# A change to a kernel

A Trainium2 kernel in raw Bass. Each change is traced through the code before it is run; then its result is given, and at the end why.

## The inputs

From the reference program:

~~~python
D_MODEL = 1024
BATCH = 1
SEQ = 256
DEPTH = 2
DEC_BATCH = 8
DEC_SEQ = 8
PAST_LEN = 256
PAGE_SIZE = 128
MIX_W = D_MODEL // 2
HG_DK = 128
HG_HEADS = MIX_W // HG_DK
HG_DV = MIX_W // HG_HEADS
HG_CHUNK = 64
NSA_HD = 64
NSA_HEADS = MIX_W // NSA_HD
NSA_KV_HEADS = 2
NSA_GROUP = NSA_HEADS // NSA_KV_HEADS
KV_W = NSA_KV_HEADS * NSA_HD
CMP_BLOCK = 32
CMP_STRIDE = 16
SLC_BLOCK = 64
TOP_N = 16
WINDOW = 512
WIN_QBLOCK = 128
SLC_QBLOCK = 64
ROPE_THETA = 500000.0
ROPE_DIM = NSA_HD // 4
D_FF = ((8 * D_MODEL // 3) + 127) // 128 * 128
CONV_W = 3
N_BRANCH = 2
NORM_EPS = 1e-6
NEG_INF = -1e30
LB_FLOOR = 1e-30
FORCE_SCORE = 1e9
IN_SIZES = (MIX_W, MIX_W, MIX_W, MIX_W, MIX_W, KV_W, KV_W, KV_W, KV_W, KV_W, KV_W, 3 * NSA_HEADS, N_BRANCH * D_MODEL)
kernel_name = 'hgrn2_nsa_convffn_hybrid_step'
~~~

The reference program's inputs, by name, type and shape:

~~~text
x_prompt: float32 [1, 256, 1024]
x_sample: float32 [8, 8, 1024]
cache_cmp_kv: float32 [2, 20, 128, 2, 2, 64]
cache_slc_kv: float32 [2, 20, 128, 2, 2, 64]
cache_win_kv: float32 [2, 8, 256, 2, 2, 64]
state_hgrn: float32 [2, 8, 4, 128, 128]
state_conv: float32 [2, 8, 2, 2816]
page_table: int32 [8, 2]
norm_mix: float32 [2, 1024]
w_in: float32 [2, 1024, 5400]
hg_lower: float32 [2, 512]
hg_norm: float32 [2, 128]
cmp_pe: float32 [2, 2, 32, 64]
cmp_w1: float32 [2, 2, 32, 64, 64]
cmp_w2: float32 [2, 2, 64, 64]
w_branch: float32 [2, 2, 512, 1024]
w_out: float32 [2, 1024, 1024]
norm_ffn: float32 [2, 1024]
w_gate_up: float32 [2, 1024, 5632]
conv_w: float32 [2, 3, 2816]
conv_b: float32 [2, 2816]
w_down: float32 [2, 2816, 1024]
norm_final: float32 [1024]
~~~

## The kernel

This version passes the check below. Parts that the changes do not touch are left out, as marked.

~~~python
from contextlib import ExitStack
import concourse.bass as bass
from concourse import mybir
F32 = mybir.dt.float32
I32 = mybir.dt.int32
ALU = mybir.AluOpType
ACT = mybir.ActivationFunctionType
AX = mybir.AxisListType
P = 128
D, DEPTH, SEQ, NSEQ, STEPS, PAST = 1024, 2, 256, 8, 8, 256
PAGE, NPAGE, POOLN = 128, 2, 20
MIX, HH, HD = 512, 4, 128
NH, KVH, GRP, ND = 8, 2, 4, 64
KD = D // P
SMP = NSEQ * STEPS
T = SEQ + SMP
DFF = 2816
NJ = DFF // P
JPB = 2
NCB = 15
NCS = NSEQ + 1
CHUNK = 64
NEG = -1e30
EPS = 1e-6
SCALE = ND ** -0.5
DIN = 5400
C_HQ, C_HF, C_HI, C_HG, C_NQ, C_KC, C_KS, C_GT, C_MG = 0, 512, 1024, 1536, 2048, 2560, 2816, 3328, 3352
TM = [P, P, SMP]
LEVELS = [0, 1, 2, 4, 8, 16, 32]
SLOT = 4096
NSLOT = 4
MGB = 6
DOWN = [[6, 6, 5, 5], [8, 8, 6]]
BLOCKS = (["par", "cmp", "w_kvc", "w_kvn", "w_nq", "w_hf", "w_hq", "w_cmp", "w_hi", "w_hg", "kv0", "kv1", "mg0", "mg1",
           "st0", "st1", "br0", "mg2", "br1", "mg3", "wo0", "wo1"] + [f"ff{n}" for n in range(NJ // JPB)]
          + [f"dn{mh}_{n}" for mh in range(2) for n in range(len(DOWN[mh]))])
NBLK = len(BLOCKS)
assert NBLK % NSLOT == 0
BNO = {b: n for n, b in enumerate(BLOCKS)}
DMAS = {b: 1 for b in BLOCKS}
DMAS.update(par=7, cmp=2 * NSEQ, w_kvc=2, w_cmp=4, kv0=4 * NPAGE + 4, kv1=4 * NPAGE + 4, st0=2, st1=2, br0=3,
            br1=3)
for _n in range(4):
    DMAS[f"mg{_n}"] = 2
for _n in range(NJ // JPB):
    DMAS[f"ff{_n}"] = 2
SLOT_TOTAL = [16 * sum(DMAS[b] for b in BLOCKS[s::NSLOT]) for s in range(NSLOT)]
LANDED = {b: 16 * sum(DMAS[c] for c in BLOCKS[n % NSLOT:n + 1:NSLOT]) for b, n in BNO.items()}
LAST_USE = {"par": "cst", "w_kvc": "kvc2", "w_kvn": "kvn2", "w_nq": "nq3", "w_hf": "hf3",
            "w_hq": "hq3", "w_cmp": "vc2", "w_hi": "hi2", "kv0": "ov5", "kv1": "ov7", "w_hg": "hg3"}
LAST_USE.update({f"mg{n}": f"mgb{2 * n + 1}" for n in range(4)})
LAST_USE.update({f"{b}{n}": f"{u}{4 * n + 3}" for b, u in (("br", "brb"), ("wo", "wo")) for n in range(2)})
LAST_USE.update({f"ff{n}": f"u{JPB * n + JPB - 1}" for n in range(NJ // JPB)})
LAST_USE.update({f"dn{mh}_{len(DOWN[mh]) - 1}": f"dn{mh}_3" for mh in range(2)})
UNITS = [(i, g) for i in range(2) for g in range(KVH)]
def mm_plan():
    out = [(f"kvc{i}", "A") for i in range(3)] + [(f"kvn{i}", "A") for i in range(3)]
    out += [(f"nq{m}", "A") for m in range(4)] + [(f"hf{h}", "A") for h in range(HH)]
    out += [(f"hq{h}", "V") for h in range(HH)] + [(f"hi{i}", "A") for i in range(3)]
    out += [(f"hg{h}", "V") for h in range(HH)]
    for m in range(KD):
        out += [(f"mga{m}", "A"), (f"mgb{m}", "A")]
    out += [(f"wo{m}", "V") for m in range(KD)]
    for j in range(NJ):
        out += [(f"g{j}", "A"), (f"u{j}", "V")]
    return out + [(f"dn0_{m}", "V") for m in range(4)]
# ... lines 67 to 94 left out
def level_plan(k):
    return [(f"lv{k}", "V")] + ([(f"lvs{k}", "V")] if LEVELS[k] < STEPS else [])
MM_PLAN, AX_PLAN = mm_plan(), ax_plan()
class Banks:
    def __init__(self, plan, banks, full, emptied):
        self.no = {name: n for n, (name, _) in enumerate(plan)}
        self.plan, self.banks, self.full, self.emptied = plan, banks, full, emptied
    def bank(self, name):
        return self.banks[self.no[name] % len(self.banks)]
    def filled(self, name):
        return self.full, self.no[name] + 1
    def emptied_at(self, name):
        n = self.no[name]
        who = self.plan[n][1]
        return self.emptied[who], sum(1 for _, e in self.plan[:n + 1] if e == who)
    def vacant(self, name):
        n = self.no[name] - len(self.banks)
        return self.emptied_at(self.plan[n][0]) if n >= 0 else None
class Steps:
    def __init__(self, eng):
        self.eng, self.count, self.last = eng, {}, None
    def up(self, sem):
        self.count[sem.name] = self.count.get(sem.name, 0) + 1
        self.last = (sem, self.count[sem.name])
        return sem, 1
    def settled(self):
        return self.last
CONST = {}
# ... lines 123 to 128 left out
NCONST = _at
def hybrid_step(nc, x_prompt, x_sample, cache_cmp, cache_slc, cache_win, state_hgrn, state_conv, page_table, norm_mix,
# ... lines 131 to 134 left out
    with ctx:
        def sb(name, cols, dt=F32):
            return ctx.enter_context(nc.sbuf_tensor(name, [P, cols], dt))
        def sem(name):
            return ctx.enter_context(nc.semaphore(name))
        ring = sb("ring", NSLOT * SLOT)
        xT = sb("xT", KD * T)[:, :].rearrange("p (k t) -> p k t", k=KD)
        hT = sb("hT", KD * T)[:, :].rearrange("p (k t) -> p k t", k=KD)
        cst_all = sb("consts", NCONST)
        mixb = sb("mixb", 14592)
        attb = sb("attb", 4608)
        kvb = sb("kvb", 2 * 4 * PAST)
        kvT = kvb[:, :].rearrange("p (w b t) -> p w b t", w=2, b=4)
        qT = sb("qT", 4 * T)[:, :].rearrange("p (m t) -> p m t", m=4)
        qS = sb("qS", NSEQ * GRP * STEPS)[:, :].rearrange("p (b r s) -> p b r s", b=NSEQ, r=GRP)
        ctok = sb("ctok", 3 * 256)[:, :].rearrange("p (i c) -> p i c", i=3)
        stok = sb("stok", 3 * 512)[:, :].rearrange("p (i c) -> p i c", i=3)
        ktn = sb("ktn", 2 * T)[:, :].rearrange("p (w t) -> p w t", w=2)
        vc = sb("vc", NCS * 2 * ND)[:, :].rearrange("p (s g d) -> p s g d", s=NCS, g=2)
        kcT = sb("kcT", NCS * NCB)[:, :].rearrange("p (s n) -> p s n", s=NCS)
        oN = sb("oN", 4 * T)[:, :].rearrange("p (m t) -> p m t", m=4)
        gts = sb("gts", 3 * 24)[:, :].rearrange("p (i c) -> p i c", i=3)
        gsel = sb("gsel", 12)[:, :].rearrange("p (h c) -> p h c", h=2)
        gtmp = sb("gtmp", 24)
        prm = sb("prm", 160)
        cstT = sb("cstT", NJ * 16)[:, :].rearrange("p (j c) -> p j c", j=NJ)
        glast = kvb[:, 512:512 + NJ * 18].rearrange("p (j c) -> p j c", j=NJ)
# ... lines 162 to 164 left out
        rs = kvb[:, 0:T]
# ... lines 166 to 174 left out
        def con(name, rows=P):
            a, b = CONST[name]
            return cst_all[0:rows, a:b]
        ident, ones = con("ident"), con("ones")
        def part(buf, at, cols):
            return buf[:, at:at + cols]
        def heads(at):
            return part(mixb, at, HH * T).rearrange("p (h t) -> p h t", h=HH)
# ... lines 183 to 191 left out
        sP = part(mixb, 11520, 4 * 512).rearrange("p (c h v) -> p c h v", c=4, h=HH)
        vX = part(mixb, 13568, NSEQ * P).rearrange("p (b v) -> p b v", b=NSEQ)
        sq = part(mixb, 0, KD * T).rearrange("p (k t) -> p k t", k=KD)
        act = part(mixb, 0, NJ * T).rearrange("p (j t) -> p j t", j=NJ)
        xin = part(mixb, 4096, 3 * D).rearrange("p (i c) -> p i c", i=3)
        yout = part(mixb, 4096, 3 * D).rearrange("p (i c) -> p i c", i=3)
        cmpT = attb[:, :].rearrange("p (v g s t) -> p v g s t", v=2, g=2, s=NCS)
# ... lines 199 to 210 left out
        GX = SEQ + 2 + NSEQ * (STEPS + 2)
        gext = [part(attb, GX * n, GX) for n in range(2)]
        cvt = [part(attb, 680 + T * n, T) for n in range(2)]
        cvo = part(attb, 1320, DFF)
        S1 = CHUNK
        def slot(b):
            s = BNO[b] % NSLOT
            return ring[:, s * SLOT:(s + 1) * SLOT]
        def kt_of(b, n, width):
            return slot(b)[:, 0:n * width].rearrange("p (k c) -> p k c", k=n)
        mmb = [ctx.enter_context(nc.psum_tensor(f"mm{n}", [P, 512], F32)) for n in range(4)]
        axb = [ctx.enter_context(nc.psum_tensor(f"ax{n}", [P, 512], F32)) for n in range(4)]
        landed = [sem(f"ring_landed{s}") for s in range(NSLOT)]
        arrived, cleared = sem("arrived"), sem("cleared")
        spare = sem("spare")
        consts_in, copied = sem("consts_in"), sem("window_copied")
        first = {}
        def lsem(name):
            s = sem(name)
            first.setdefault("range", []).append(s)
            return s
        down_read = lsem("down_block_read")
        stored = lsem("outputs_stored")
        state_stored = [lsem("state_stored0"), lsem("state_stored1")]
        mm_full, mm_act, mm_dve = lsem("mm_full"), lsem("mm_emptied_by_act"), lsem("mm_emptied_by_dve")
        ax_full, ax_act, ax_dve = lsem("ax_full"), lsem("ax_emptied_by_act"), lsem("ax_emptied_by_dve")
        dve_step, act_step, pool_step = lsem("dve_step"), lsem("act_step"), lsem("pool_step")
        squares_dve, squares_act, rs_ready, h_ready = (lsem("squares_dve"), lsem("squares_act"), lsem("rs_ready"),
                                                       lsem("h_ready"))
        x_ready = lsem("x_ready")
# ... lines 241 to 253 left out
        pre_ready, tap_ready, conv_ready, gelu_ready, act_ready = (lsem("prefix_ready"), lsem("tap_ready"),
                                                                   lsem("conv_ready"), lsem("gelu_ready"),
                                                                   lsem("act_ready"))
        glast_ready, cvo_ready, xin_in, y_ready = lsem("glast_ready"), lsem("cvo_ready"), lsem("x_in"), lsem("y_ready")
        reset = first["range"]
        nums = sorted(s.num for s in reset)
        assert nums == list(range(nums[0], nums[0] + len(nums)))
        MM = Banks(MM_PLAN, mmb, mm_full, {"A": mm_act, "V": mm_dve})
        AXR = Banks(AX_PLAN, axb, ax_full, {"A": ax_act, "V": ax_dve})
        NSTORE_LAYER = 2 + 3 + 3 + 1 + 2
        def landed_at(b, l):
            return landed[BNO[b] % NSLOT], l * SLOT_TOTAL[BNO[b] % NSLOT] + LANDED[b]
        def depart(eng, l):
            eng.sem_inc(arrived, 1)
            eng.wait_ge(cleared, l + 1)
        block = ctx.enter_context(nc.Block())
        @block.sync
        def _(sp):
            def ld(b, out, in_):
                sp.dma_start(out, in_).then_inc(landed[BNO[b] % NSLOT], 16)
            def page(n, lay):
                pg = sp.value_load(pages[0:1, n:n + 1], min_val=0, max_val=POOLN - 1)
                return lay * POOLN + pg
            def lay1(x, lay):
                return x[bass.DynSlice(lay, 1)] if not isinstance(lay, int) else x[lay:lay + 1]
            def load(b, lay):
# ... lines 280 to 338 left out
                else:
# ... lines 340 to 345 left out
                    if b == "w_kvc":
                        ld(b, v[:, :, 256:280], lay1(w, lay)[:, :, C_GT:C_GT + 24].rearrange(
                            "o (k p) c -> p (o k) c", p=P))
            def store(out, in_, s=stored):
                sp.dma_start(out, in_).then_inc(s, 16)
            def flat3(x, lay):
                return lay1(x, lay).rearrange("o b s v g d -> (o b s) (v g d)")
            def stores_before(b, lay):
# ... lines 354 to 358 left out
                                "o (a t) v g d -> (o a) (t v g d)", a=8)).then_inc(copied, 16)
                if b == "w_hi":
                    sp.wait_ge(mm_act, 3)
                    store(lay1(cmp_p, lay).rearrange("o b (p a) v g d -> (o b p) a (v g d)", a=2), ctok[:, 0:2, :])
                    store(flat3(cmp_s, lay), ctok[0:SMP, 2, :])
                    sp.wait_ge(k_roped, 3)
                    for w, (op, os) in enumerate(((slc_p, slc_s), (win_p, None))):
                        store(lay1(op, lay).rearrange("o b (i p) v g d -> (o b p) i (v g d)", p=P),
                              stok[:, 0:2, 256 * w:256 * w + 256])
                        if os is not None:
                            store(flat3(os, lay), stok[0:SMP, 2, 256 * w:256 * w + 256])
                    store(lay1(win_s, lay)[:, :, PAST - STEPS:PAST].rearrange("o b s v g d -> (o b) s (v g d)"),
                          stok[0:SMP, 2, 256:512])
                if b == BLOCKS[-1]:
                    sp.wait_ge(cvo_ready, 6)
                    store(lay1(cv_p, lay).rearrange("o b w c -> (o b w) c"), cvo[0:2, :])
                    store(lay1(cv_s, lay).rearrange("o b w c -> (o b w) c"), cvo[2:18, :])
                if b == "st0":
                    sp.wait_ge(s_ready, 4)
                    store(lay1(hg_p, lay).rearrange("o b h p v -> p (o b h) v"), sP[:, 3])
                if b in ("st0", "st1"):
                    n = int(b[2])
                    v = slot(b)[:, 0:2048].rearrange("p (h b v) -> p h b v", h=2, b=NSEQ)
                    for h in range(2):
                        sp.wait_ge(sn_ready, 2 * n + h + 1)
                        store(lay1(hg_s, lay)[:, :, 2 * n + h].rearrange("o b p v -> p (o b) v"), v[:, h],
                              state_stored[n])
# ... lines 386 to 395 left out
            def clear(l):
                sp.wait_ge(arrived, 4 * (l + 1))
                sp.sem_inc(spare, 1)
                sp.sem_clear(range(nums[0], nums[-1] + 1))
                sp.sem_inc(cleared, 1)
            def layer(lay, last):
                for n, b in enumerate(BLOCKS):
                    stores_before(b, lay)
                    if n + NSLOT < NBLK or not last:
                        if b == "cmp":
                            sp.wait_ge(rows_ready, NSEQ)
                        elif b in LAST_USE:
                            R = MM if LAST_USE[b] in MM.no else AXR
                            sp.wait_ge(*R.filled(LAST_USE[b]))
                        elif b.startswith("dn"):
                            sp.wait_ge(down_read, [c for c in BLOCKS if c[:2] == "dn" and c not in LAST_USE].index(b) + 1)
                        load(BLOCKS[(n + NSLOT) % NBLK], lay + (n + NSLOT) // NBLK)
                sp.wait_ge(stored, 16 * NSTORE)
                clear(lay + 1)
            NSTORE = 2 + 2 + 1 + 1 + 1 + 2
            clear(0)
            with sp.Fori(0, DEPTH - 1) as lay:
                layer(lay, False)
            layer(DEPTH - 1, True)
            sp.wait_ge(y_ready, 1)
            store(y_p.rearrange("b (i p) c -> p (b i) c", p=P), yout[:, 0:2, :])
            store(y_s.rearrange("b s c -> (b s) c"), yout[0:SMP, 2, :])
            sp.wait_ge(stored, 32)
            sp.wait_ge(copied, 16 * DEPTH * NSEQ)
        @block.tensor
        def _(pe):
            def begin(R, name):
                w = R.vacant(name)
                if w:
                    pe.wait_ge(*w)
                return R.bank(name)
            def mm(out, lhsT, rhs, start, stop):
                return nc.tensor.matmul(out, lhsT, rhs, start=start, stop=stop)
            def tr(out, in_):
                return nc.tensor.transpose(out, in_, ident[0:in_.shape[0], 0:in_.shape[0]])
# ... lines 436 to 448 left out
            def norm(name, l_sq):
                bank = begin(AXR, name)
                for k in range(KD):
                    if k == 0:
                        pe.wait_ge(squares_dve, l_sq)
                    if k == 4:
                        pe.wait_ge(squares_act, l_sq)
                    last = mm(bank[:, 0:T], ones, sq[:, k, :], k == 0, k == KD - 1)
                last.then_inc(ax_full, 1)
            def feature_tile(name, w, cols, need_h=None):
                bank = begin(MM, name)
                for k in range(KD):
                    if need_h is not None:
                        pe.wait_ge(h_ready, need_h + k + 1)
                    last = mm(bank[:, 0:T], cols(w, k), hT[:, k, :], k == 0, k == KD - 1)
                last.then_inc(mm_full, 1)
            def plain(w, c0):
                return lambda v, k: v[:, k, c0:c0 + P]
            def hgrn_values(i, l):
                if i == 0:
                    pe.wait_ge(*landed_at("w_hi", l))
                w = kt_of("w_hi", KD, 512)
                bank = begin(MM, f"hi{i}")
                for k in range(KD):
                    last = mm(bank[0:TM[i], :], hT[:, k, P * i:P * i + TM[i]], w[:, k, :], k == 0, k == KD - 1)
                last.then_inc(mm_full, 1)
            def out_gate(h, l):
                if h == 0:
                    pe.wait_ge(*landed_at("w_hg", l))
                w = kt_of("w_hg", KD, 512)
                feature_tile(f"hg{h}", w, plain(w, P * h))
            def merge_gates(m, l):
                mg = f"mg{m // 2}"
                if m % 2 == 0:
                    pe.wait_ge(*landed_at(mg, l))
                w = kt_of(mg, KD, 512)
                feature_tile(f"mga{m}", w, plain(w, P * (m % 2)))
                feature_tile(f"mgb{m}", w, plain(w, 256 + P * (m % 2)))
# ... lines 487 to 583 left out
            def layer(l):
# ... lines 585 to 788 left out
                for m in range(KD):
                    if m % 4 == 0:
                        pe.wait_ge(*landed_at(f"wo{m // 4}", l))
                    w = kt_of(f"wo{m // 4}", KD, 512)
                    bank = begin(MM, f"wo{m}")
                    for k in range(KD):
                        if m == 0:
                            pe.wait_ge(merged_ready, k + 1)
                        last = mm(bank[:, 0:T], w[:, k, P * (m % 4):P * (m % 4) + P], merged[:, k, :], k == 0, k == KD - 1)
                    last.then_inc(mm_full, 1)
                norm("norm2", 2)
                for j in range(NJ):
                    b = f"ff{j // JPB}"
                    if j % JPB == 0:
                        pe.wait_ge(*landed_at(b, l))
                    w = kt_of(b, KD, 512)
                    feature_tile(f"g{j}", w, plain(w, P * (j % JPB)), KD if j == 0 else None)
                    feature_tile(f"u{j}", w, plain(w, 256 + P * (j % JPB)))
                for mh, R in ((0, MM), (1, AXR)):
                    if mh == 1:
                        pe.wait_ge(glast_ready, 1)
                        for n in range(6):
                            bank = begin(AXR, f"cv{n}")
                            for y in range(4 if n < 5 else 2):
                                last = tr(bank[0:18, P * y:P * y + P], glast[:, 4 * n + y, :])
                            last.then_inc(ax_full, 1)
                    k = 0
                    for n, kn in enumerate(DOWN[mh]):
                        b = f"dn{mh}_{n}"
                        pe.wait_ge(*landed_at(b, l))
                        w = kt_of(b, kn, 512)
                        for kk in range(kn):
                            for m in range(4):
                                bank = begin(R, f"dn{mh}_{m}") if k == 0 else R.bank(f"dn{mh}_{m}")
                                if mh == 0 and m == 0:
                                    pe.wait_ge(act_ready, k + 1)
                                last = mm(bank[:, 0:T], w[:, kk, P * m:P * m + P], act[:, k, :], k == 0, k == NJ - 1)
                                if k == NJ - 1:
                                    last.then_inc(R.full, 1)
                            k += 1
                        if k < NJ:
                            last.then_inc(down_read, 1)
                pe.wait_ge(x_ready, 2 * KD)
            with pe.Fori(0, DEPTH) as l:
                layer(l)
# ... lines 834 to 853 left out
        def _(sc):
            def A(out, in_, f, **kw):
                return nc.scalar.activation(out, in_, f, **kw)
# ... lines 857 to 860 left out
            def norm(st, src_wait, n, bank):
                if src_wait:
                    sc.wait_ge(*src_wait)
                A(sq[:, 4:8, :], xT[:, 4:8, :], ACT.Square).then_inc(*st.up(squares_act))
                sc.wait_ge(*bank[1])
                A(rs[:, 0:T], bank[0][:, 0:T], ACT.Ln, bias=epsb[:, 0:1], scale=1.0 / D).then_inc(*st.up(ax_act))
                sc.wait_ge(*st.settled())
                A(rs[:, 0:T], rs[:, 0:T], ACT.Exp, scale=-0.5).then_inc(*st.up(rs_ready))
            def layer(l):
                st = Steps(sc)
                AB, MB = AXR.bank, MM.bank
                def take(R, name):
                    sc.wait_ge(*R.filled(name))
                    return R.bank(name)
# ... lines 875 to 917 left out
                def hgrn_values(i):
                    bank = take(MM, f"hi{i}")
                    A(vH[0:TM[i], i, :], bank[0:TM[i], :], ACT.Copy).then_inc(*st.up(mm_act))
                def out_gate(h):
                    bank = take(MM, f"hg{h}")
                    A(gH[:, h, :], bank[:, 0:T], ACT.Sigmoid).then_inc(*st.up(sig_ready))
                def merge_gates(m):
                    for dst, name in ((merged[:, m, :], f"mga{m}"), (mgs[:, m % MGB, :], f"mgb{m}")):
                        bank = take(MM, name)
                        if m >= MGB and name[2] == "b":
                            sc.wait_ge(merged_ready, m - MGB + 1)
                        A(dst, bank[:, 0:T], ACT.Sigmoid).then_inc(*st.up(mm_act))
# ... lines 930 to 965 left out
                for hb in range(2):
# ... lines 967 to 970 left out
                    for g in range(KVH):
# ... lines 972 to 987 left out
                        A(snewT[0:SMP, 0:2, :].rearrange("p x c -> p (x c)"), bank[0:SMP, 0:256], ACT.Copy)
                        A(snewT[0:NCB, 2, :], bank[0:NCB, 256:384], ACT.Copy).then_inc(*st.up(ax_act))
                sc.wait_ge(kl_ready, len(LEVELS) + 1)
                for h in range(HH):
                    sc.wait_ge(*AXR.emptied_at(f"oo{h}"))
                    A(sqH[:, h, :], oS[:, h, :], ACT.Square).then_inc(*st.up(sqo_ready))
                merge_gates(4)
                for h in range(HH):
                    bank = take(AXR, f"on{h}")
                    A(rsH[:, h, :], bank[:, 0:T], ACT.Ln, bias=epsb[:, 0:1], scale=1.0 / HD).then_inc(*st.up(ax_act))
                sc.wait_ge(*st.settled())
                A(rsH[:, :, :], rsH[:, :, :], ACT.Exp, scale=-0.5).then_inc(*st.up(rso_ready))
                for m in range(5, KD):
                    merge_gates(m)
                norm(st, (x_ready, KD), 2, (AB("norm2"), AXR.filled("norm2")))
                for j in range(NJ):
                    bank = take(MM, f"g{j}")
                    gx, cv = gext[j % 2], cvt[j % 2]
                    if j == 0:
                        sc.wait_ge(pre_ready, 1)
                    if j >= 2:
                        sc.wait_ge(conv_ready, j - 1)
                        sc.wait_ge(pre_ready, j + 1)
                        sc.wait_ge(act_ready, j - 1)
                    A(gx[:, 2:2 + SEQ], bank[:, 0:SEQ], ACT.Copy)
                    A(gx[:, 2 + SEQ:GX].rearrange("p (b s) -> p b s", b=NSEQ)[:, :, 2:2 + STEPS],
                      bank[:, SEQ:T].rearrange("p (b s) -> p b s", b=NSEQ), ACT.Copy)
                    A(cv, bank[:, 0:T], ACT.Identity, bias=prm[:, 17 + j:18 + j],
                      scale=prm[:, 39 + 2 * NJ + j:40 + 2 * NJ + j]).then_inc(*st.up(mm_act))
                    sc.wait_ge(conv_ready, j + 1)
                    A(cv, cv, ACT.Gelu_apprx_tanh).then_inc(*st.up(gelu_ready))
                sc.wait_ge(*st.settled())
            with sc.Fori(0, DEPTH) as l:
                layer(l)
                depart(sc, l + 1)
            norm(Steps(sc), None, 1, (axb[0], (ax_full, 1)))
        @block.vector
        def _(ve):
            V = nc.vector
# ... lines 1027 to 1035 left out
            def link(ins):
                ins.then_inc(*st.up(dve_step))
                ve.wait_ge(*st.settled())
# ... lines 1039 to 1054 left out
            def make_h(st, n, gain):
                ve.wait_ge(rs_ready, n)
                for k in range(KD):
                    V.scalar_tensor_tensor(hT[:, k, :], xT[:, k, :], gain[:, k:k + 1], rs[:, 0:T], ALU.mult,
                                           ALU.mult).then_inc(*st.up(h_ready))
            def layer(l):
                st = Steps(ve)
                def link(ins):
                    ins.then_inc(*st.up(dve_step))
                    ve.wait_ge(*st.settled())
                def take(R, name):
                    ve.wait_ge(*R.filled(name))
                    return R.bank(name)
# ... lines 1068 to 1143 left out
                def normalise(n, cols):
                    link(V.tensor_scalar(sm[:, cols], sm[:, cols], 1e-30, None, ALU.max))
                    link(V.reciprocal(sm[:, cols], sm[:, cols]))
                def out_gate(h):
                    ve.wait_ge(sig_ready, 2 * HH + h + 1)
                    V.tensor_tensor(gH[:, h, :], MM.bank(f"hg{h}")[:, 0:T], gH[:, h, :], ALU.mult).then_inc(
                        *st.up(mul_ready))
                    ve.wait_ge(*st.settled())
                    ve.sem_inc(*st.up(mm_dve))
# ... lines 1153 to 1304 left out
                for m in range(KD):
                    ve.wait_ge(mm_act, 17 + 2 * m + 2)
                    for buf, name in ((merged[:, m, :], f"bra{m}"), (mgs[:, m % MGB, :], f"brb{m}")):
                        bank = take(AXR, name)
                        V.tensor_tensor(buf, bank[:, 0:T], buf, ALU.mult).then_inc(*st.up(ax_dve))
                for m in range(KD):
                    bank = take(MM, f"wo{m}")
                    V.tensor_tensor(xT[:, m, :], xT[:, m, :], bank[:, 0:T], ALU.add).then_inc(*st.up(x_ready))
                    ve.wait_ge(*st.settled())
                    ve.sem_inc(*st.up(mm_dve))
                V.tensor_tensor(sq[:, 0:4, :], xT[:, 0:4, :], xT[:, 0:4, :], ALU.mult).then_inc(*st.up(squares_dve))
                make_h(st, 2, prm[:, 8:16])
                for j in range(NJ):
                    gx, cv = gext[j % 2], cvt[j % 2]
                    ve.wait_ge(mm_act, 33 + j + 1)
                    ve.wait_ge(pre_ready, j + 1)
                    gs3 = gx[:, 2 + SEQ:GX].rearrange("p (b s) -> p b s", b=NSEQ)
# ... lines 1322 to 1330 left out
                    last.then_inc(*st.up(conv_ready))
                    ve.wait_ge(gelu_ready, j + 1)
                    bank = take(MM, f"u{j}")
                    V.tensor_tensor(act[:, j, :], cv, bank[:, 0:T], ALU.mult).then_inc(*st.up(act_ready))
                    ve.wait_ge(*st.settled())
                    ve.sem_inc(*st.up(mm_dve))
                for m in range(4):
                    bank = take(MM, f"dn0_{m}")
                    V.tensor_tensor(xT[:, m, :], xT[:, m, :], bank[:, 0:T], ALU.add).then_inc(*st.up(x_ready))
                for n in range(6):
                    bank = take(AXR, f"cv{n}")
                    w = P * (4 if n < 5 else 2)
                    V.tensor_copy(cvo[0:18, 512 * n:512 * n + w], bank[0:18, 0:w]).then_inc(*st.up(cvo_ready))
                    ve.wait_ge(*st.settled())
                    ve.sem_inc(*st.up(ax_dve))
                for m in range(4):
                    bank = take(AXR, f"dn1_{m}")
                    V.tensor_tensor(xT[:, 4 + m, :], xT[:, 4 + m, :], bank[:, 0:T], ALU.add).then_inc(*st.up(x_ready))
                ve.wait_ge(*st.settled())
            with ve.Fori(0, DEPTH) as l:
                layer(l)
                depart(ve, l + 1)
            st = Steps(ve)
            V.tensor_tensor(sq[:, 0:4, :], xT[:, 0:4, :], xT[:, 0:4, :], ALU.mult).then_inc(*st.up(squares_dve))
            make_h(st, 1, pro[:, 8:16])
            n = 0
# ... lines 1357 to 1365 left out
        def _(po):
            G = nc.gpsimd
# ... lines 1368 to 1371 left out
                def link(ins):
                    ins.then_inc(*st.up(pool_step))
                    po.wait_ge(*st.settled())
                def pair_rows(q, src):
                    G.tensor_copy(craw[:, q, :].rearrange("p (x a d) -> p x a d", x=4, a=2),
                                  src.rearrange("p a (x d) -> p x a d", x=4)).then_inc(*st.up(rows_ready))
# ... lines 1378 to 1470 left out
def shape_constants(np):
    out = np.zeros((P, NCONST), np.float32)
    def put(name, v):
        a, b = CONST[name]
        v = np.asarray(v, np.float32)
        out[:v.shape[0], a:b] = v.reshape(v.shape[0], -1)
# ... lines 1477 to 1486 left out
    def angles(pos):
        return pos.astype(np.float32)[:, None] * inv[None, :].astype(np.float32)
    pos = np.concatenate([np.arange(SEQ), PAST + np.tile(np.arange(STEPS), NSEQ)])
    def table(pos):
        ang = angles(pos)
        c, s = np.ones((ND, len(pos)), np.float32), np.zeros((ND, len(pos)), np.float32)
        c[:half] = c[half:2 * half] = np.cos(ang).T
        s[:half] = s[half:2 * half] = np.sin(ang).T
        return np.tile(c, (2, 1)), np.tile(s, (2, 1))
# ... lines 1496 to 1525 left out
_INS = ["x_prompt", "x_sample", "cache_cmp_kv", "cache_slc_kv", "cache_win_kv", "state_hgrn", "state_conv", "page_table",
        "norm_mix", "w_in", "hg_lower", "hg_norm", "cmp_pe", "cmp_w1", "cmp_w2", "w_branch", "w_out", "norm_ffn",
        "w_gate_up", "conv_w", "conv_b", "w_down", "norm_final"]
_KV = (2, KVH, ND)
_OUTS = [(1, SEQ, D), (NSEQ, STEPS, D), (DEPTH, 1, SEQ) + _KV, (DEPTH, NSEQ, STEPS) + _KV, (DEPTH, 1, SEQ) + _KV,
         (DEPTH, NSEQ, STEPS) + _KV, (DEPTH, 1, SEQ) + _KV, (DEPTH, NSEQ, PAST) + _KV, (DEPTH, 1, HH, HD, HD),
         (DEPTH, NSEQ, HH, HD, HD), (DEPTH, 1, 2, DFF), (DEPTH, NSEQ, 2, DFF)]
def kernel(**inputs):
# ... lines 1534 to 1538 left out
    for name in _INS:
        a = np.ascontiguousarray(inputs[name])
        arrays[f"in_{name}"] = a
        args.append(nc.dram_tensor(f"in_{name}", a.shape, mybir.dt.from_np(a.dtype), kind="ExternalInput").ap())
    a = shape_constants(np)
    arrays["in_constants"] = a
    args.append(nc.dram_tensor("in_constants", a.shape, F32, kind="ExternalInput").ap())
    for i, shape in enumerate(_OUTS):
        args.append(nc.dram_tensor(f"out_{i}", shape, F32, kind="ExternalOutput").ap())
# ... lines 1548 to 1551 left out
~~~

## The check

Each version is built for the chip and then run in the instruction-level simulator with its race detector on. The run must end, and the outputs must be finite and agree with the reference within bounds. A version can fail by a data race, a semaphore race, a deadlock, NaN or inf, wrong values, a read of memory that it has not written, or a refusal by the build. The simulator fills memory that was never written with NaN and refuses most reads of bytes that still belong to an earlier tile. The race detector takes semaphore waits and drains, with what follows from them, as order. Queue order serves between TensorE's matmuls and transposes, except in the row-tile case below; on another engine it does not order a compute instruction's write after an earlier compute instruction's read, whatever the distance. It also counts as data races, when nothing orders them, two engines on one PSUM bank and 32-partition quadrant, reads included; two matmuls from different row tiles of one tiling mode into one bank and quadrant; and two Pool instructions in which different Q7 cores both read or both write the same 16 partitions, the cores being counted from each operand's start partition. A wait on an engine's compute instruction covers its earlier compute instructions. Most reads of SBUF or PSUM bytes last written under another tensor's name are refused, padding included.

## Change 1, to the kernel above

~~~diff
--- before.py
+++ after.py
@@ -2,6 +2,7 @@
 import concourse.bass as bass
 from concourse import mybir
 F32 = mybir.dt.float32
+F32R = mybir.dt.float32r
 I32 = mybir.dt.int32
 ALU = mybir.AluOpType
 ACT = mybir.ActivationFunctionType
@@ -52,6 +53,11 @@
 LAST_USE.update({f"{b}{n}": f"{u}{4 * n + 3}" for b, u in (("br", "brb"), ("wo", "wo")) for n in range(2)})
 LAST_USE.update({f"ff{n}": f"u{JPB * n + JPB - 1}" for n in range(NJ // JPB)})
 LAST_USE.update({f"dn{mh}_{len(DOWN[mh]) - 1}": f"dn{mh}_3" for mh in range(2)})
+SPLIT = [(f"ff{j // JPB}", j % JPB, KD) for j in range(NJ)]
+for _mh in range(2):
+    for _n, _kn in enumerate(DOWN[_mh]):
+        SPLIT += [(f"dn{_mh}_{_n}", 0, (_kn + 1) // 2), (f"dn{_mh}_{_n}", (_kn + 1) // 2, _kn // 2)]
+UNIT_COLS = 2048
 UNITS = [(i, g) for i in range(2) for g in range(KVH)]
 def mm_plan():
     out = [(f"kvc{i}", "A") for i in range(3)] + [(f"kvn{i}", "A") for i in range(3)]
@@ -137,22 +143,27 @@
             return ctx.enter_context(nc.sbuf_tensor(name, [P, cols], dt))
         def sem(name):
             return ctx.enter_context(nc.semaphore(name))
+        ring_at = (nc.sbuf_base + 31) // 32 * 32
         ring = sb("ring", NSLOT * SLOT)
         xT = sb("xT", KD * T)[:, :].rearrange("p (k t) -> p k t", k=KD)
+        hT_at = (nc.sbuf_base + 31) // 32 * 32
         hT = sb("hT", KD * T)[:, :].rearrange("p (k t) -> p k t", k=KD)
         cst_all = sb("consts", NCONST)
+        mixb_at = (nc.sbuf_base + 31) // 32 * 32
         mixb = sb("mixb", 14592)
         attb = sb("attb", 4608)
+        work_at = (nc.sbuf_base + 31) // 32 * 32
+        work = sb("work", 7048)
         kvb = sb("kvb", 2 * 4 * PAST)
         kvT = kvb[:, :].rearrange("p (w b t) -> p w b t", w=2, b=4)
-        qT = sb("qT", 4 * T)[:, :].rearrange("p (m t) -> p m t", m=4)
-        qS = sb("qS", NSEQ * GRP * STEPS)[:, :].rearrange("p (b r s) -> p b r s", b=NSEQ, r=GRP)
-        ctok = sb("ctok", 3 * 256)[:, :].rearrange("p (i c) -> p i c", i=3)
-        stok = sb("stok", 3 * 512)[:, :].rearrange("p (i c) -> p i c", i=3)
-        ktn = sb("ktn", 2 * T)[:, :].rearrange("p (w t) -> p w t", w=2)
-        vc = sb("vc", NCS * 2 * ND)[:, :].rearrange("p (s g d) -> p s g d", s=NCS, g=2)
-        kcT = sb("kcT", NCS * NCB)[:, :].rearrange("p (s n) -> p s n", s=NCS)
-        oN = sb("oN", 4 * T)[:, :].rearrange("p (m t) -> p m t", m=4)
+        qT = work[:, 0:4 * T].rearrange("p (m t) -> p m t", m=4)
+        qS = work[:, 1280:1536].rearrange("p (b r s) -> p b r s", b=NSEQ, r=GRP)
+        ktn = work[:, 1536:1536 + 2 * T].rearrange("p (w t) -> p w t", w=2)
+        vc = work[:, 2176:2176 + NCS * 2 * ND].rearrange("p (s g d) -> p s g d", s=NCS, g=2)
+        kcT = work[:, 3328:3328 + NCS * NCB].rearrange("p (s n) -> p s n", s=NCS)
+        ctok = work[:, 5000:5768].rearrange("p (i c) -> p i c", i=3)
+        stok = work[:, 3464:5000].rearrange("p (i c) -> p i c", i=3)
+        oN = work[:, 5768:5768 + 4 * T].rearrange("p (m t) -> p m t", m=4)
         gts = sb("gts", 3 * 24)[:, :].rearrange("p (i c) -> p i c", i=3)
         gsel = sb("gsel", 12)[:, :].rearrange("p (h c) -> p h c", h=2)
         gtmp = sb("gtmp", 24)
@@ -192,7 +203,13 @@
         sP = part(mixb, 11520, 4 * 512).rearrange("p (c h v) -> p c h v", c=4, h=HH)
         vX = part(mixb, 13568, NSEQ * P).rearrange("p (b v) -> p b v", b=NSEQ)
         sq = part(mixb, 0, KD * T).rearrange("p (k t) -> p k t", k=KD)
-        act = part(mixb, 0, NJ * T).rearrange("p (j t) -> p j t", j=NJ)
+        ring_r = nc.alloc_sbuf_tensor_at("ring_low", [P, NSLOT * SLOT], F32R, offset=ring_at)
+        work_r = nc.alloc_sbuf_tensor_at("high_parts", [P, 2 * UNIT_COLS + KD * T], F32R, offset=work_at)
+        act_r = nc.alloc_sbuf_tensor_at("act_parts", [P, 2 * NJ * T], F32R, offset=mixb_at)
+        h_low = nc.alloc_sbuf_tensor_at("h_low", [P, KD * T], F32R, offset=hT_at)[:, :].rearrange(
+            "p (k t) -> p k t", k=KD)
+        h_high = part(work_r, 2 * UNIT_COLS, KD * T).rearrange("p (k t) -> p k t", k=KD)
+        act_high, act_low = (part(act_r, NJ * T * n, NJ * T).rearrange("p (j t) -> p j t", j=NJ) for n in range(2))
         xin = part(mixb, 4096, 3 * D).rearrange("p (i c) -> p i c", i=3)
         yout = part(mixb, 4096, 3 * D).rearrange("p (i c) -> p i c", i=3)
         cmpT = attb[:, :].rearrange("p (v g s t) -> p v g s t", v=2, g=2, s=NCS)
@@ -216,6 +233,17 @@
         def slot(b):
             s = BNO[b] % NSLOT
             return ring[:, s * SLOT:(s + 1) * SLOT]
+        def unit_of(u, buf):
+            b, a, n = SPLIT[u]
+            s = (BNO[b] % NSLOT) * SLOT
+            if b[:2] == "ff":
+                return buf[:, s:s + SLOT].rearrange("p (k h c) -> p k h c", k=KD, h=4)[:, :, a::2, :]
+            return buf[:, s + 512 * a:s + 512 * (a + n)].rearrange("p (k h c) -> p k h c", k=n, h=4)
+        def unit_high(u):
+            b, _, n = SPLIT[u]
+            at = UNIT_COLS * (u % 2)
+            h = 2 if b[:2] == "ff" else 4
+            return work_r[:, at:at + n * h * P].rearrange("p (k h c) -> p k h c", k=n, h=h)
         def kt_of(b, n, width):
             return slot(b)[:, 0:n * width].rearrange("p (k c) -> p k c", k=n)
         mmb = [ctx.enter_context(nc.psum_tensor(f"mm{n}", [P, 512], F32)) for n in range(4)]
@@ -229,7 +257,9 @@
             s = sem(name)
             first.setdefault("range", []).append(s)
             return s
-        down_read = lsem("down_block_read")
+        down_read = lsem("down_unit_read")
+        kv_stored = lsem("keys_and_values_stored")
+        w_high, w_low, h_hi, h_lo = lsem("weights_high"), lsem("weights_low"), lsem("h_high"), lsem("h_low_ready")
         stored = lsem("outputs_stored")
         state_stored = [lsem("state_stored0"), lsem("state_stored1")]
         mm_full, mm_act, mm_dve = lsem("mm_full"), lsem("mm_emptied_by_act"), lsem("mm_emptied_by_dve")
@@ -260,7 +290,14 @@
         assert nums == list(range(nums[0], nums[0] + len(nums)))
         MM = Banks(MM_PLAN, mmb, mm_full, {"A": mm_act, "V": mm_dve})
         AXR = Banks(AX_PLAN, axb, ax_full, {"A": ax_act, "V": ax_dve})
-        NSTORE_LAYER = 2 + 3 + 3 + 1 + 2
+        down_units = [u for u, (b, _, _) in enumerate(SPLIT) if b[:2] == "dn"]
+        down_inner = [u for u in down_units if u + 1 < len(SPLIT) and SPLIT[u + 1][0][:3] == SPLIT[u][0][:3]]
+        def unit_read(u):
+            if u < NJ:
+                return MM.filled(f"u{u}")
+            if u in down_inner:
+                return down_read, down_inner.index(u) + 1
+            return (MM if SPLIT[u][0][2] == "0" else AXR).filled(f"{SPLIT[u][0][:3]}_3")
         def landed_at(b, l):
             return landed[BNO[b] % NSLOT], l * SLOT_TOTAL[BNO[b] % NSLOT] + LANDED[b]
         def depart(eng, l):
@@ -359,16 +396,16 @@
                                 "o (a t) v g d -> (o a) (t v g d)", a=8)).then_inc(copied, 16)
                 if b == "w_hi":
                     sp.wait_ge(mm_act, 3)
-                    store(lay1(cmp_p, lay).rearrange("o b (p a) v g d -> (o b p) a (v g d)", a=2), ctok[:, 0:2, :])
-                    store(flat3(cmp_s, lay), ctok[0:SMP, 2, :])
+                    store(lay1(cmp_p, lay).rearrange("o b (p a) v g d -> (o b p) a (v g d)", a=2), ctok[:, 0:2, :], kv_stored)
+                    store(flat3(cmp_s, lay), ctok[0:SMP, 2, :], kv_stored)
                     sp.wait_ge(k_roped, 3)
                     for w, (op, os) in enumerate(((slc_p, slc_s), (win_p, None))):
                         store(lay1(op, lay).rearrange("o b (i p) v g d -> (o b p) i (v g d)", p=P),
-                              stok[:, 0:2, 256 * w:256 * w + 256])
+                              stok[:, 0:2, 256 * w:256 * w + 256], kv_stored)
                         if os is not None:
-                            store(flat3(os, lay), stok[0:SMP, 2, 256 * w:256 * w + 256])
+                            store(flat3(os, lay), stok[0:SMP, 2, 256 * w:256 * w + 256], kv_stored)
                     store(lay1(win_s, lay)[:, :, PAST - STEPS:PAST].rearrange("o b s v g d -> (o b) s (v g d)"),
-                          stok[0:SMP, 2, 256:512])
+                          stok[0:SMP, 2, 256:512], kv_stored)
                 if b == BLOCKS[-1]:
                     sp.wait_ge(cvo_ready, 6)
                     store(lay1(cv_p, lay).rearrange("o b w c -> (o b w) c"), cvo[0:2, :])
@@ -408,11 +445,11 @@
                             R = MM if LAST_USE[b] in MM.no else AXR
                             sp.wait_ge(*R.filled(LAST_USE[b]))
                         elif b.startswith("dn"):
-                            sp.wait_ge(down_read, [c for c in BLOCKS if c[:2] == "dn" and c not in LAST_USE].index(b) + 1)
+                            sp.wait_ge(*unit_read(max(u for u in down_units if SPLIT[u][0] == b)))
                         load(BLOCKS[(n + NSLOT) % NBLK], lay + (n + NSLOT) // NBLK)
                 sp.wait_ge(stored, 16 * NSTORE)
                 clear(lay + 1)
-            NSTORE = 2 + 2 + 1 + 1 + 1 + 2
+            NSTORE = 1 + 2
             clear(0)
             with sp.Fori(0, DEPTH - 1) as lay:
                 layer(lay, False)
@@ -461,6 +498,18 @@
                     if need_h is not None:
                         pe.wait_ge(h_ready, need_h + k + 1)
                     last = mm(bank[:, 0:T], cols(w, k), hT[:, k, :], k == 0, k == KD - 1)
+                last.then_inc(mm_full, 1)
+            def split_products(out, high, low, x_high, x_low, start, stop):
+                mm(out, high, x_high, start, False)
+                mm(out, high, x_low, False, False)
+                return mm(out, low, x_high, False, stop)
+            def split_tile(name, u, h, need_h):
+                bank = begin(MM, name)
+                for k in range(KD):
+                    if need_h:
+                        pe.wait_ge(h_lo, k + 1)
+                    last = split_products(bank[:, 0:T], unit_high(u)[:, k, h, :], unit_of(u, ring_r)[:, k, h, :],
+                                          h_high[:, k, :], h_low[:, k, :], k == 0, k == KD - 1)
                 last.then_inc(mm_full, 1)
             def plain(w, c0):
                 return lambda v, k: v[:, k, c0:c0 + P]
@@ -798,36 +847,33 @@
                     last.then_inc(mm_full, 1)
                 norm("norm2", 2)
                 for j in range(NJ):
-                    b = f"ff{j // JPB}"
-                    if j % JPB == 0:
-                        pe.wait_ge(*landed_at(b, l))
-                    w = kt_of(b, KD, 512)
-                    feature_tile(f"g{j}", w, plain(w, P * (j % JPB)), KD if j == 0 else None)
-                    feature_tile(f"u{j}", w, plain(w, 256 + P * (j % JPB)))
-                for mh, R in ((0, MM), (1, AXR)):
-                    if mh == 1:
+                    pe.wait_ge(w_low, j + 1)
+                    split_tile(f"g{j}", j, 0, j == 0)
+                    split_tile(f"u{j}", j, 1, False)
+                for u in down_units:
+                    b, a, kn = SPLIT[u]
+                    mh, n = int(b[2]), int(b[4:])
+                    R = (MM, AXR)[mh]
+                    if u == NJ + 2:
                         pe.wait_ge(glast_ready, 1)
-                        for n in range(6):
-                            bank = begin(AXR, f"cv{n}")
-                            for y in range(4 if n < 5 else 2):
-                                last = tr(bank[0:18, P * y:P * y + P], glast[:, 4 * n + y, :])
+                        for c in range(6):
+                            bank = begin(AXR, f"cv{c}")
+                            for y in range(4 if c < 5 else 2):
+                                last = tr(bank[0:18, P * y:P * y + P], glast[:, 4 * c + y, :])
                             last.then_inc(ax_full, 1)
-                    k = 0
-                    for n, kn in enumerate(DOWN[mh]):
-                        b = f"dn{mh}_{n}"
-                        pe.wait_ge(*landed_at(b, l))
-                        w = kt_of(b, kn, 512)
-                        for kk in range(kn):
-                            for m in range(4):
-                                bank = begin(R, f"dn{mh}_{m}") if k == 0 else R.bank(f"dn{mh}_{m}")
-                                if mh == 0 and m == 0:
-                                    pe.wait_ge(act_ready, k + 1)
-                                last = mm(bank[:, 0:T], w[:, kk, P * m:P * m + P], act[:, k, :], k == 0, k == NJ - 1)
-                                if k == NJ - 1:
-                                    last.then_inc(R.full, 1)
-                            k += 1
-                        if k < NJ:
-                            last.then_inc(down_read, 1)
+                    pe.wait_ge(w_low, u + 1)
+                    for kk in range(kn):
+                        k = sum(DOWN[mh][:n]) + a + kk
+                        for m in range(4):
+                            bank = begin(R, f"dn{mh}_{m}") if k == 0 else R.bank(f"dn{mh}_{m}")
+                            if mh == 0 and m == 0:
+                                pe.wait_ge(act_ready, k + 1)
+                            last = split_products(bank[:, 0:T], unit_high(u)[:, kk, m, :], unit_of(u, ring_r)[:, kk, m, :],
+                                                  act_high[:, k, :], act_low[:, k, :], k == 0, k == NJ - 1)
+                            if k == NJ - 1:
+                                last.then_inc(R.full, 1)
+                    if u in down_inner:
+                        last.then_inc(down_read, 1)
                 pe.wait_ge(x_ready, 2 * KD)
             with pe.Fori(0, DEPTH) as l:
                 layer(l)
@@ -999,8 +1045,24 @@
                 A(rsH[:, :, :], rsH[:, :, :], ACT.Exp, scale=-0.5).then_inc(*st.up(rso_ready))
                 for m in range(5, KD):
                     merge_gates(m)
+                def split(u):
+                    if u == 0:
+                        sc.wait_ge(kv_stored, 16 * 6)
+                    if u == 0 or SPLIT[u][0] != SPLIT[u - 1][0]:
+                        sc.wait_ge(*landed_at(SPLIT[u][0], l))
+                        sc.sem_inc(spare, 1)
+                    if u >= 2:
+                        sc.wait_ge(*unit_read(u - 2))
+                    A(unit_high(u), unit_of(u, ring), ACT.Copy).then_inc(*st.up(w_high))
+                split(0)
+                split(1)
                 norm(st, (x_ready, KD), 2, (AB("norm2"), AXR.filled("norm2")))
+                for k in range(KD):
+                    sc.wait_ge(h_ready, KD + k + 1)
+                    A(h_high[:, k, :], hT[:, k, :], ACT.Copy).then_inc(*st.up(h_hi))
                 for j in range(NJ):
+                    if j:
+                        split(j + 1)
                     bank = take(MM, f"g{j}")
                     gx, cv = gext[j % 2], cvt[j % 2]
                     if j == 0:
@@ -1016,6 +1078,8 @@
                       scale=prm[:, 39 + 2 * NJ + j:40 + 2 * NJ + j]).then_inc(*st.up(mm_act))
                     sc.wait_ge(conv_ready, j + 1)
                     A(cv, cv, ACT.Gelu_apprx_tanh).then_inc(*st.up(gelu_ready))
+                for u in range(NJ + 1, len(SPLIT)):
+                    split(u)
                 sc.wait_ge(*st.settled())
             with sc.Fori(0, DEPTH) as l:
                 layer(l)
@@ -1307,14 +1371,30 @@
                     for buf, name in ((merged[:, m, :], f"bra{m}"), (mgs[:, m % MGB, :], f"brb{m}")):
                         bank = take(AXR, name)
                         V.tensor_tensor(buf, bank[:, 0:T], buf, ALU.mult).then_inc(*st.up(ax_dve))
+                def split(u):
+                    ve.wait_ge(w_high, u + 1)
+                    V.tensor_tensor(unit_of(u, ring_r), unit_of(u, ring), unit_high(u).bitcast(F32),
+                                    ALU.subtract).then_inc(*st.up(w_low))
                 for m in range(KD):
+                    if m >= KD - 2:
+                        split(m - KD + 2)
                     bank = take(MM, f"wo{m}")
                     V.tensor_tensor(xT[:, m, :], xT[:, m, :], bank[:, 0:T], ALU.add).then_inc(*st.up(x_ready))
                     ve.wait_ge(*st.settled())
                     ve.sem_inc(*st.up(mm_dve))
                 V.tensor_tensor(sq[:, 0:4, :], xT[:, 0:4, :], xT[:, 0:4, :], ALU.mult).then_inc(*st.up(squares_dve))
-                make_h(st, 2, prm[:, 8:16])
+                ve.wait_ge(rs_ready, 2)
+                for k in range(KD + 2):
+                    if k < KD:
+                        V.scalar_tensor_tensor(hT[:, k, :], xT[:, k, :], prm[:, 8 + k:9 + k], rs[:, 0:T], ALU.mult,
+                                               ALU.mult).then_inc(*st.up(h_ready))
+                    if k >= 2:
+                        ve.wait_ge(h_hi, k - 1)
+                        V.tensor_tensor(h_low[:, k - 2, :], hT[:, k - 2, :], h_high[:, k - 2, :].bitcast(F32),
+                                        ALU.subtract).then_inc(*st.up(h_lo))
                 for j in range(NJ):
+                    if j:
+                        split(j + 1)
                     gx, cv = gext[j % 2], cvt[j % 2]
                     ve.wait_ge(mm_act, 33 + j + 1)
                     ve.wait_ge(pre_ready, j + 1)
@@ -1331,18 +1411,24 @@
                     last.then_inc(*st.up(conv_ready))
                     ve.wait_ge(gelu_ready, j + 1)
                     bank = take(MM, f"u{j}")
-                    V.tensor_tensor(act[:, j, :], cv, bank[:, 0:T], ALU.mult).then_inc(*st.up(act_ready))
+                    V.tensor_tensor(cv, cv, bank[:, 0:T], ALU.mult).then_inc(*st.up(mm_dve))
                     ve.wait_ge(*st.settled())
-                    ve.sem_inc(*st.up(mm_dve))
-                for m in range(4):
-                    bank = take(MM, f"dn0_{m}")
-                    V.tensor_tensor(xT[:, m, :], xT[:, m, :], bank[:, 0:T], ALU.add).then_inc(*st.up(x_ready))
-                for n in range(6):
-                    bank = take(AXR, f"cv{n}")
-                    w = P * (4 if n < 5 else 2)
-                    V.tensor_copy(cvo[0:18, 512 * n:512 * n + w], bank[0:18, 0:w]).then_inc(*st.up(cvo_ready))
-                    ve.wait_ge(*st.settled())
-                    ve.sem_inc(*st.up(ax_dve))
+                    link(V.tensor_copy(act_high[:, j, :], cv))
+                    V.tensor_tensor(act_low[:, j, :], cv, act_high[:, j, :].bitcast(F32), ALU.subtract).then_inc(
+                        *st.up(act_ready))
+                for u in range(NJ + 1, len(SPLIT)):
+                    if u == NJ + 5:
+                        for n in range(6):
+                            bank = take(AXR, f"cv{n}")
+                            w = P * (4 if n < 5 else 2)
+                            V.tensor_copy(cvo[0:18, 512 * n:512 * n + w], bank[0:18, 0:w]).then_inc(*st.up(cvo_ready))
+                            ve.wait_ge(*st.settled())
+                            ve.sem_inc(*st.up(ax_dve))
+                    split(u)
+                    if u == NJ + 10:
+                        for m in range(4):
+                            bank = take(MM, f"dn0_{m}")
+                            V.tensor_tensor(xT[:, m, :], xT[:, m, :], bank[:, 0:T], ALU.add).then_inc(*st.up(x_ready))
                 for m in range(4):
                     bank = take(AXR, f"dn1_{m}")
                     V.tensor_tensor(xT[:, 4 + m, :], xT[:, 4 + m, :], bank[:, 0:T], ALU.add).then_inc(*st.up(x_ready))
~~~

### Trace

1. The diff, hunk by hunk.
- `F32R` is defined.
- `SPLIT`: 22 ff units (u 0..21), then 14 down units (u 22..35); `UNIT_COLS` = 2048.
- `ring_at`, `hT_at`, `mixb_at`, `work_at` are recorded; `qT`, `qS`, `ktn`, `vc`, `kcT`, `stok`, `ctok`, `oN` become views of one `work` of 7048 columns.
- Aliases `ring_r`, `work_r`, `act_r`, `h_low` in float32r, on top of `ring`, `work`, `mixb`, `hT`.
- `unit_of`, `unit_high`.
- Semaphores `kv_stored`, `w_high`, `w_low`, `h_hi`, `h_lo`; `down_read` is counted per unit through `unit_read`.
- Six stores move to `kv_stored`; `NSTORE` = 3; the SP wait for dn blocks changes.
- TensorE: three matmuls per product; the `cv` transposes move to u = 24.
- ScalarE: `split(u)` and the `h_high` copies.
- VectorE: `split(u)`, `h_low`, `act_high`, `act_low`; the `cv` and `dn0` evacuations move.

2. Space. The old tensors sum to 1280+256+768+1536+640+1152+135+1280 = 7047 columns against 7048, so nothing grows. `work_r` holds 6656 ≤ 7048, `act_r` 14080 ≤ 14592. Whether `sb` places each tensor at the rounded `*_at` is builder behaviour that is not printed.

3. Operand legality. ScalarE and VectorE write float32r in SBUF; matmul operands are float32r on both sides, 128 by 128 stationary and 320 moving columns, output fp32 in one bank. `unit_of` has partition plus three free dims. The Trainium skill, page "PSUM — Partial Sum Buffer", mentions float32r matmuls as measured on trn2. Both SBUF inputs of every new subtract start at partition 0, one quadrant. Whether the builder accepts float32r outputs from these engines the Trainium skill does not say.

4. Names. `unit_of(u, ring)` is written by the DMA under `ring`, read under `ring` by both splits, then written under `ring_low` and read so by TensorE. Do units overlap? ff0 has u=0 at h-columns 0 and 2 (`0::2`) and u=1 at 1 and 3 (`1::2`), disjoint. dn0_2 (kn 5) has rows 0..2 and 3..4, disjoint. A 4-row down unit fills 4·4·128 = 2048 columns, one of the two unit buffers of `work_r`. `hT[:, k]` is written by VectorE under `hT`, read by ScalarE after `h_ready`, then read and overwritten as `h_low` after `h_hi` ≥ k+1. Next-layer reads of `work`, `mixb` and `hT` under their old names lie partly in lines left out. `yout` is written in left-out lines too.

5. `split(0)` and `split(1)` overwrite `work` 0..4095: `qT`, `qS`, `ktn`, `vc`, `kcT` and `stok` up to 4095. The DMA readers are closed by `sc.wait_ge(kv_stored, 16 * 6)`: 2 + (2+1) + 1 = 6 stores. Are the TensorE readers finished? Before `split(0)`, `merge_gates(7)` takes mgb7 and then passes `sc.wait_ge(merged_ready, m - MGB + 1)` = 2, and the `on{h}` banks were taken earlier. `merged_ready` follows the branch products, which consume `oN`, the end of attention. That chain runs partly through left-out lines and is plausible there.

6. `h_high` occupies `work` 4096..6655: `stok`, `ctok`, and `oN` (5768..). It is written after `take` of norm2 (`sc.wait_ge(*bank[1])`), a TensorE count past the wo and branch matmuls, which covers the reads of `oN`.

7. Early splits, deadlock? ff0 is block 22, loaded at n=18 (mg... br1) after `LAST_USE["br1"]` = brb7 filled. Both u=0 and u=1 lie in ff0. ScalarE `split(0)` therefore waits on brb7, which needs TensorE and VectorE progress gated on `mm_act` 17+2m+2, all given by `merge_gates(7)` before the split. VectorE does `split(0)` at m=6 of the wo loop, needing only `w_high`. No cycle forms.

8. The ff loop. ScalarE trip j≥1 does `split(j+1)`, waiting for `unit_read(j-1)` = u{j-1} filled. u{j-1} needs `w_low` ≥ j and its bank vacated by u{j-3}. VectorE gave `w_low` = j at the start of trip j-1 (`split(j)` gives j+1). Landing: j=1 needs ff1 (loaded after wo0's last use); j=21 needs dn0_0, block 33, loaded at n=29 = ff7 after u15. VectorE trip j waits `w_high` ≥ j+2, given at ScalarE's trip j start. Every wait is fed by an earlier trip.

9. `cv` reuse. The in-place multiply, the copy and the subtract all touch `cv`; `act_ready` now fires on the last reader, and ScalarE waits `act_ready ≥ j-1` before rewriting `cvt[j % 2]`. `settled` orders the copy after the multiply, `link` orders the subtract. `mm_dve` still rises once per u{j}. `act_high` over `sq` is written after u0 filled, later than norm2.

10. Down units. `down_inner`: u=22..28 (28 → 29 both "dn0"), not 29, then 30..34, not 35: 12 entries. ScalarE `split(23)` waits u21 filled, `split(24)` waits `down_read` 1. TensorE at u=22, k=0, needs dn0_0..3 banks vacated by g20, u20, g21, u21; done. At u=24 TensorE transposes cv0..5 over four banks. cv4 needs cv0 emptied, which VectorE does at `u == NJ + 5` = 27, after `split(23)` to `split(26)`.

11. Following that. VectorE `split(25)` waits `w_high` ≥ 26, from ScalarE `split(25)`, which waits `unit_read(23)` = `down_read` 2, given at the end of u=23: reached. VectorE `split(26)` waits `w_high` ≥ 27, from ScalarE `split(26)`, which waits `unit_read(24)` = `down_read` 3. That increment sits on the last matmul of unit 24, issued after the transposes. TensorE stands in `begin(AXR, "cv4")`, at `vacant`: entry n-4 of the plan. If cv0..cv5 are consecutive in `AX_PLAN`, that is cv0, whose emptying is `ve.sem_inc(*st.up(ax_dve))` at u=27.

12. Does the finding depend on the unprinted `ax_plan`? `bank` is plan index mod 4, and `filled` counts `ax_full` increments in TensorE issue order, so the six `cv` entries are consecutive. Six entries on four banks force cv4 onto cv0's bank, and the printed evacuator is VectorE. The cycle is: TensorE cv4 waits `ax_dve` (VectorE, u=27); VectorE `split(26)` waits `w_high` 27; ScalarE `split(26)` waits `down_read` 3; `down_read` 3 comes behind cv4 on TensorE. Index check: `range(NJ + 1, len(SPLIT))` starts at 23, and the `cv` block precedes `split(27)` but follows `split(26)`. No schedule breaks this.

13. The rest. The SP wait for dn0_0 is `unit_read(23)` = 2. The `dn0` evacuation at u=32 and `NSTORE` = 1+2 are consistent, but are never reached in layer 0.

14. Ranking. A build refusal over float32r, or a race or name refusal in left-out lines, would come earlier, but none follows from the printed lines. The cycle of step 12 is certain on every schedule in the first layer, so the run should stop there in a deadlock.

Verdict before the run: it deadlocks (chance of passing: 3 in 100).

### Result

The version deadlocked.

~~~text
DeadlockException: Deadlock detected!
simulate(): machine quiescent with 21 timeline(s) still parked — deadlock:
  core 0 I-4246: parked on SemWait { wait: SyncWait { sync_type: semaphore, id: 123, ant_name: Some("ax_emptied_by_dve"), wait_mode: sem_ge_imm, wait_value: Some(106), wait_reg: None }, receive_overhead_ns: 29 }
  core 0 I-5400: parked on SemWait { wait: SyncWait { sync_type: semaphore, id: 109, ant_name: Some("down_unit_read"), wait_mode: sem_ge_imm, wait_value: Some(3), wait_reg: None }, receive_overhead_ns: 8 }
  core 0 I-655: parked on SemWait { wait: SyncWait { sync_type: semaphore, id: 109, ant_name: Some("down_unit_read"), wait_mode: sem_ge_imm, wait_value: Some(4), wait_reg: None }, receive_overhead_ns: 0 }
[cut]
~~~

## Trying a fix

Step 12 found this cycle. I-4246 is TensorE at `cv4`, waiting on `ax_emptied_by_dve`; I-5400 is ScalarE's `split(26)`, waiting for `down_unit_read` 3. VectorE must empty `cv0` before it waits for `w_high` 27, so its block belongs before `split(26)`. I-655, at 4, is SP behind both.

~~~diff
--- before.py
+++ after.py
@@ -1418,5 +1418,5 @@
                         *st.up(act_ready))
                 for u in range(NJ + 1, len(SPLIT)):
-                    if u == NJ + 5:
+                    if u == NJ + 4:
                         for n in range(6):
                             bank = take(AXR, f"cv{n}")
~~~

At u = 26 VectorE has given `w_low` 26, enough for TensorE's units 23 to 25, and the `cv` banks are emptied before `split(26)` waits. ScalarE's `split(25)` needs only `down_read` 2, given before the transposes. No count changes. The risk is a hidden fault: `act_low` reaches over `sP[:, 3]`, whose store is awaited by no engine that writes there, though ff0's later load on the same queue probably orders it. Left-out readers of the shared buffers are the other risk. Chance of passing: 74 in 100.

The patched version passed the check.

The run confirms that emptying the `cv` banks before `split(26)` cures the wait cycle, though the patched version was not run on a chip. It gives up no part of the change and adds no wait; only VectorE's order moves. The transposes at `u == NJ + 2` could be moved to `u == NJ + 8`, past the `dn0` units, instead, but only if VectorE's block moves later too, for example to `u == NJ + 8`: at `u == NJ + 5` it would wait for `cv0` before giving the `w_low` 28 that TensorE's unit 27 needs. The pass does not show what orders the `sP[:, 3]` store before `act_low`.

## Why change 1 failed

A group of writes that needs more banks than `AXR` rotates can finish only if the evacuating engine, before it empties a bank that the group reuses, waits for nothing that comes with or after the write that needs that bank. The rule comes from the code, from `vacant` and the queue order. Before the change the transposes came after all `dn0` matmuls, and VectorE had no `split` ahead of the evacuation. The waits are explicit semaphore counts, so a chip would hang in the same way (not run).

The trace in hindsight. Steps 11 and 12 decided it, closing the cycle through the count of `down_read`. Step 8 is false in "ff1 (loaded after wo0's last use)": ff1 is block 23, loaded at n=19 = mg3 after `mgb7` is filled, and wo0 (block 20) frees the slot of ff2. Step 8 is also off by one on `w_low`: the count j comes from `split(j-1)`, while trip j-1 runs `split(j)` and gives j+1. Its last sentence is too broad as well: the `w_high` j+2 that VectorE awaits in trip j is given by ScalarE in the same trip. None of these slips touches the verdict. Steps 4 and 5 rested on left-out lines, and step 12 inferred `ax_plan`. The pass of the patched version settles, for the build and the simulator only, the doubts on float32r outputs, alias placement and tensor names.

To carry over. When a change moves a group of TensorE writes that needs more PSUM banks than its rotation holds, find the engine that empties them and list every wait ahead of that evacuation. None of those waits may depend, directly or through another engine, on a TensorE increment that comes with or after the write that needs the emptied bank.
